# A change to a kernel

A Trainium2 kernel in raw Bass. Each change is traced through the code before it is run; then its result is given, and at the end why.

## The inputs

From the reference program:

~~~python
D_MODEL = 1024
BATCH = 1
SEQ = 256
DEPTH = 2
GRID_W = 64
CTX_LEN = 256
EPS = 1e-6
ROPE_THETA = 10000.0
F32 = jnp.float32
A_HEADS = 4
A_QK_DIM = 64
A_V_DIM = 2 * A_QK_DIM
A_WIDTH = A_HEADS * A_V_DIM
A_PROJ = 2 * (A_HEADS * 2 * A_QK_DIM) + A_WIDTH
Q_BLOCK = 128
B_HEADS = 8
B_HEAD = 64
B_WIDTH = B_HEADS * B_HEAD
B_DECAY_LORA = 64
B_AAA_LORA = 64
B_GATE_LORA = 128
B_GN_EPS = 64e-5
B_PROJ = 3 * B_WIDTH + B_DECAY_LORA + B_AAA_LORA + B_GATE_LORA
C_HEADS = 8
C_HEAD = 64
C_WIDTH = C_HEADS * C_HEAD
C_GROUPS = 2
C_REP = C_HEADS // C_GROUPS
C_STATE = 128
C_CONV = 5
C_CHUNK = 128
C_CONV_DIM = C_WIDTH + 2 * C_GROUPS * C_STATE
C_PROJ = C_WIDTH + C_CONV_DIM + 2 * C_HEADS
D_HEADS = 4
D_KEY = 64
D_VAL = 128
D_WIDTH = D_HEADS * D_VAL
D_GATE_LORA = 16
D_GATE_TAU = 16.0
D_CHUNK = 64
D_PROJ = 2 * D_HEADS * D_KEY + 2 * D_WIDTH + D_GATE_LORA
MLP_HIDDEN = 4 * D_MODEL
EVEN_IN = A_PROJ + B_PROJ
ODD_IN = C_PROJ + D_PROJ
MIX_WIDTH = A_WIDTH + B_WIDTH
def setup_inputs(seed=0):
    out = dict(first_inputs(seed))
    for name, value in second_inputs(seed + 1).items():
        if name != "x":
            out[name + "_2"] = value
    return out
def setup_inputs(seed=0):
    import zlib
    import numpy as np
    out = dict(_drawn_inputs(seed))
    spreads = {}
    factors = {'l0_norm1': 3.296,
     'l0_lam_q1': 4.634,
     'l0_lam_q2': 64.0,
     'l0_lam_k2': 4.171,
     'l0_subln': 10.654,
     'l0_w2_f': 8.0,
     'l0_w2_b': 8.0,
     'l0_a0': 8.0,
     'l0_k_k': 10.434,
     'l0_k_a': 3.922,
     'l0_lnx_w': 7.284,
     'l0_lnx_b': 43.844,
     'l1_conv_b': 6.772,
     'l1_d_skip': 200.0,
     'l1_ssm_norm': 28.752,
     'l1_gk_b_f': 8.0,
     'l1_gk_b_b': 8.0,
     'l1_gla_norm': 43.996,
     'sink_2': 8.0,
     'l0_norm2': 3.631,
     'l1_norm2': 5.185,
     'l1_dt_bias_f': 26.616,
     'l1_dt_bias_b': 29.624,
     'l1_a_log_b': 26.816,
     'l1_a_log_f': 8.0}
    for name, (base, spread) in spreads.items():
        noise = np.random.default_rng([zlib.crc32(name.encode()), seed]).standard_normal(out[name].shape)
        drawn = base * np.exp(spread * noise) if base else spread * noise
        out[name] = __import__('jax').numpy.asarray(drawn.astype(out[name].dtype))
    for name, factor in factors.items():
        out[name] = (out[name] * factor).astype(out[name].dtype)
    return out
~~~

## The kernel

This version passes the check below. Parts that the changes do not touch are left out, as marked.

~~~python
from contextlib import ExitStack
import numpy as np
import concourse.bass as bass
from concourse import mybir
F32 = mybir.dt.float32
F32R = mybir.dt.float32r
I32 = mybir.dt.int32
ALU = mybir.AluOpType
ACT = mybir.ActivationFunctionType
AX_X = mybir.AxisListType.X
P = 128
D = 1024
KT = D // P
LAT = 256
TOK = 512
CH = 128
NCH = TOK // CH
# ... lines 18 to 42 left out
def first_constants():
# ... lines 44 to 51 left out
    for n, (strict, incl) in enumerate(((j < i, j <= i), (j > i, j >= i))):
# ... lines 53 to 75 left out
def second_constants():
# ... lines 77 to 80 left out
    for n, m in enumerate((np.cos(ang), np.sin(ang))):
# ... lines 82 to 85 left out
    for n, m in enumerate((np.cos(ang), -np.sin(ang))):
# ... lines 87 to 108 left out
     ("g_pre_ffn_2", 16), ("g_post_ffn_2", 16)],
]
COL = {}
for _n, _tile in enumerate(ROWS):
    _r = 0
    for _name, _count in _tile:
# ... lines 115 to 121 stand in the diff
    def sem(self, what):
        s = self.nc.alloc_semaphore(f"{self.name}_{what}")
# ... lines 124 to 130 stand in the diff
        self.gpsimd, self.sync = self.block.gpsimd, self.block.sync
        return self
    def __exit__(self, *failed):
        self.block.__exit__(*failed)
        if failed[0]:
            return
# ... lines 137 to 140 left out
        self.net.cleared = self.sems
class Chain:
    def __init__(self, engine, sem):
        self.engine, self.sem, self.n = engine, sem, 0
    def __call__(self, step):
        self.n += 1
        step.then_inc(self.sem, 1)
        self.engine.wait_ge(self.sem, self.n)
# ... lines 149 to 166 left out
class Net:
    def __init__(self, nc, ctx, ins, out):
# ... lines 169 to 175 left out
        self.XT = sb("XT", [P, KT, TOK])
        self.HT = sb("HT", [P, KT, TOK])
        self.PT = sb("PT", [P, 32, TOK])
        self.OT = sb("OT", [P, KT, TOK])
# ... lines 180 to 187 left out
        self.DER = sb("DER", [P, 40])
# ... lines 189 to 198 left out
        self.SC = sb("SC", [P, 7900])
        self.HR, self.OR = (self.rounded(name, [P, KT, TOK]) for name in ("HT", "OT"))
        self.PR = self.rounded("PT", [P, 32, TOK])
        self.RINGR = self.rounded("RING", [P, SLOTS, KT * SW])
        self.SCR = self.rounded("SC", [P, 2 * KT * SW])
# ... lines 204 to 229 left out
def load_stage(net, first_weights):
    nc, ins = net.nc, net.ins
    rows = net.SC[:, 0:3 * P].rearrange("p (g m) -> p g m", m=P)
    tokens = net.PT[:, 0:2 * NCH, :].rearrange("p t m -> p (t m)").rearrange("p (t d) -> p t d", d=D)
    with Stage(net, "load") as st:
# ... lines 235 to 237 left out
        own = st.sem("dve_own")
        lam_exp, lam_sums, act_own = st.sem("lam_exp"), st.sem("lam_sums"), st.sem("act_own")
# ... lines 240 to 256 left out
        def _(act):
            n = 0
            for g, tile in enumerate(ROWS):
# ... lines 260 to 267 left out
            link = Chain(act, act_own)
            act.wait_ge(cols_ready, 3)
            for n, name in enumerate(("c", "c_ctx")):
# ... lines 271 to 274 left out
        def _(pool):
# ... lines 276 to 279 left out
            for n, name in enumerate(("l1_dt_bias_f", "l1_dt_bias_b", "l1_a_log_f", "l1_a_log_b",
                                      "l1_d_skip")):
                small.append((net.HEADROW[:, 8 * n:8 * n + 8], ins[name].partition_broadcast(P)))
            small.append((net.SINKROW[:, :], ins["sink_2"].rearrange("a b -> (a b)").partition_broadcast(P)))
            for n, name in enumerate(("l0_lam_q1", "l0_lam_k1", "l0_lam_q2", "l0_lam_k2")):
                small.append((net.LAMROW[:, n, :], ins[name].partition_broadcast(P)))
            for into, of in small:
                pool.dma_start(into, of).then_inc(smalls_in, 16)
# ... lines 288 to 295 left out
        def _(pe):
# ... lines 297 to 299 left out
            for g, tile in enumerate(ROWS):
# ... lines 301 to 312 left out
        def _(dve):
            link = Chain(dve, own)
            for g, tile in enumerate(ROWS):
# ... lines 316 to 323 left out
            nc.vector.tensor_scalar(net.DER[:, 0:14], mu, 0.5, None, ALU.mult)
            nc.vector.tensor_scalar(net.DER[:, 14:28], mu, -1.0, 1.0, ALU.mult, ALU.add)
            k_a = net.PAR[:, COL["l0_k_a"]:COL["l0_k_a"] + 4]
            nc.vector.tensor_scalar(net.DER[:, 28:32], k_a, -1.0, 1.0, ALU.mult, ALU.add)
            nc.vector.tensor_scalar(net.DER[:, 32:33], net.par("l0_subln"), 1.0 - LAM_INIT, None, ALU.mult)
# ... lines 329 to 334 left out
            nc.vector.tensor_reduce(net.LAM[:, 0:2], lam[:, :, 0, :], AX_X, ALU.add).then_inc(lam_sums, 1)
# ... lines 336 to 338 left out
def feed(net, sp, w, used, following, straight=False):
# ... lines 340 to 383 left out
def high_on_act(net, act, w, sems, x=None, take=None, straight=False):
# ... lines 385 to 403 left out
def low_on_dve(net, dve, w, sems, x=None, take=None, straight=False):
# ... lines 405 to 422 left out
def product_on_pe(net, pe, w, sems, x, widths, tile_free, straight=False):
# ... lines 424 to 454 left out
def modulation_stage(net, layer, w, following):
# ... lines 456 to 458 left out
    rows = net.SC[0:4, 0:SLOTS * SW].rearrange("p (s m) -> p s m", m=SW)
    with Stage(net, f"mod{layer}") as st:
        own, c_split, high_ready, split_ready = (st.sem("dve_own"), st.sem("c_split"), st.sem("high_ready"),
# ... lines 462 to 466 left out
        def _(sp):
            feed(net, sp, w, lambda i, s: (split_ready, SLOTS * i + s + 1), following)
# ... lines 469 to 518 left out
        def _(dve):
            link = Chain(dve, own)
# ... lines 521 to 533 left out
            link(nc.vector.tensor_tensor(net.MOD[:, :, :], columns_at,
                                         net.PAR[:, bias:bias + 48].unsqueeze(2).to_broadcast([P, 48, 2]), ALU.add))
            for h in range(2):
                gain = COL[f"l{layer}_norm{h + 1}"]
                link(nc.vector.scalar_tensor_tensor(net.AFF[:, h], net.MOD[:, 24 * h + 8:24 * h + 16, :], 1.0,
                                                    net.PAR[:, gain:gain + 8].unsqueeze(2).to_broadcast([P, KT, 2]),
                                                    ALU.add, ALU.mult))
        net.spent(w)
def ada_stage(net, layer, half, n):
    nc, square = net.nc, net.PT
    with Stage(net, f"ada{layer}{half}") as st:
        squared, summed, scaled = st.sem("squared"), st.sem("summed"), st.sem("scaled")
        rstd_ready, act_own = st.sem("rstd_ready"), st.sem("act_own")
        total, rstd = net.ps[0][:, 0:n], net.SC[:, 0:n]
        parts = [(0, 0)] + ([(1, LAT)] if n > LAT else [])
        @st.scalar
        def _(act):
            for t in range(KT):
                act.activation(square[:, t, 0:n], net.XT[:, t, 0:n], ACT.Square).then_inc(squared, 1)
            inverse_roots(act, Chain(act, act_own), rstd_ready, [(summed, 1, rstd, total, 1.0 / D, net.eps(EPS))])
            for t in range(KT):
                act.wait_ge(scaled, t + 1)
                for j, at in parts:
                    act.activation(net.HT[:, t, at:at + LAT], net.HT[:, t, at:at + LAT], ACT.Identity,
                                   bias=net.MOD[:, 24 * half + t, j:j + 1])
        @st.tensor
        def _(pe):
            for t in range(KT):
                pe.wait_ge(squared, t + 1)
                last = nc.tensor.matmul(total, net.const(C_ONES), square[:, t, 0:n], start=(t == 0), stop=(t == KT - 1))
            last.then_inc(summed, 1)
        @st.vector
        def _(dve):
            dve.wait_ge(rstd_ready, 1)
            for t in range(KT):
                for j, at in parts:
                    last = nc.vector.scalar_tensor_tensor(net.HT[:, t, at:at + LAT], net.XT[:, t, at:at + LAT],
                                                          net.AFF[:, half, t, j:j + 1], rstd[:, at:at + LAT],
                                                          ALU.mult, ALU.mult)
                last.then_inc(scaled, 1)
def project_stage(net, name, w, x, widths, dst, following, straight=False, dst_tile=lambda n: n):
# ... lines 575 to 578 left out
        def _(sp):
            feed(net, sp, w, lambda i, s: (sems.used[1], SLOTS * i + s + 1), following, straight)
        @st.tensor
        def _(pe):
            product_on_pe(net, pe, w, sems, x, widths, tile_free, straight)
        @st.scalar
        def _(act):
            for m in range(2):
                act.sem_inc(tile_free[m], SLOTS)
            def take(i, s, m):
                n = widths(i, s)
                act.wait_ge(sems.used[m], SLOTS * i + s + 1)
                act.activation(dst[:, dst_tile(2 * (SLOTS * i + s) + m), 0:n], net.ps[2 * s + m][:, 0:n],
                               ACT.Copy).then_inc(tile_free[m], 1)
            high_on_act(net, act, w, sems, x, take, straight)
        @st.vector
        def _(dve):
            low_on_dve(net, dve, w, sems, x, straight=straight)
# ... lines 597 to 603 left out
        def _(sp):
            feed(net, sp, w, lambda i, s: (sems.used[1], SLOTS * i + s + 1), following)
        @st.tensor
        def _(pe):
            product_on_pe(net, pe, w, sems, x, lambda i, s: n, raised)
        @st.scalar
        def _(act):
            for m in range(2):
                act.sem_inc(raised[m], SLOTS)
            def take(i, s, m):
                act.wait_ge(sems.used[m], SLOTS * i + s + 1)
                act.activation(hidden.whole[:, 2 * (SLOTS * i + s) + m, :], net.ps[2 * s + m][:, 0:n],
                               ACT.Relu).then_inc(raised[m], 1)
            high_on_act(net, act, w, sems, x, take)
# ... lines 618 to 635 left out
        def _(sp):
            feed(net, sp, w, lambda i, s: (sems.used[1], SLOTS * i + s + 1), following)
        @st.tensor
        def _(pe):
            product_on_pe(net, pe, w, sems, x, lambda i, s: n, tile_free)
        @st.scalar
        def _(act):
            high_on_act(net, act, w, sems, x)
        @st.vector
        def _(dve):
            for m in range(2):
                dve.sem_inc(tile_free[m], SLOTS)
            def take(i, s, m):
                dve.wait_ge(sems.used[m], SLOTS * i + s + 1)
                add_gated(net, 2 * (SLOTS * i + s) + m, net.ps[2 * s + m], 16, n)
            low_on_dve(net, dve, w, sems, x, take)
        net.spent(w)
def add_gated(net, tile, bank, gate, n):
    for j, at in ((0, 0), (1, LAT))[:n // LAT]:
        into = net.XT[:, tile, at:at + LAT]
        step = net.nc.vector.scalar_tensor_tensor(into, bank[:, at:at + LAT], net.MOD[:, gate + tile, j:j + 1], into,
                                                  ALU.mult, ALU.add)
# ... lines 658 to 664 left out
        def _(sp):
            feed(net, sp, w, lambda i, s: (sems.used[1], SLOTS * i + s + 1), following)
        @st.tensor
        def _(pe):
            deep_on_pe(net, pe, w, sems, x, n, tile_free)
        @st.scalar
        def _(act):
            high_on_act(net, act, w, sems)
        @st.vector
        def _(dve):
            for m in range(2):
                dve.sem_inc(tile_free[m], across)
            def take_last(i, s, m):
                if s % w.depth == w.depth - 1:
                    dve.wait_ge(sems.used[m], SLOTS * i + s + 1)
                    group = s // w.depth
                    take(2 * (across * i + group) + m, net.ps[2 * group + m]).then_inc(tile_free[m], 1)
            low_on_dve(net, dve, w, sems, take=take_last)
# ... lines 683 to 686 left out
        def _(sp):
            for s in range(w.first()):
                net.fetch(sp, w, 0, s)
def diff_prepare_stage(net):
    nc = net.nc
    values = net.SC[:, 0:2048].rearrange("p (t m) -> p t m", m=512)
    part = net.SC[:, 2048:2048 + 2 * LAT].rearrange("p (b m) -> p b m", m=LAT)
    with Stage(net, "diff_prepare") as st:
        rotated, added, turned, own = st.sem("rotated"), st.sem("added"), st.sem("turned"), st.sem("dve_own")
# ... lines 696 to 708 left out
        def _(act):
            for t in range(NCH):
                act.wait_ge(turned, t + 1)
                act.activation(values[:, t, :], net.ps[4 + t][:, :], ACT.Copy)
        @st.vector
        def _(dve):
            link = Chain(dve, own)
            for t in range(8):
                dve.wait_ge(rotated, t + 1)
                x = net.PT[:, t, 0:LAT]
                nc.vector.tensor_tensor(part[:, t % 2], net.ps[t % 4][:, 0:LAT], net.const(C_SINA, LAT),
                                        ALU.mult).then_inc(added, 1)
                link(nc.vector.tensor_tensor(x, x, net.const(C_COSA, LAT), ALU.mult))
                dve.wait_ge(added, t + 1)
# ... lines 723 to 728 stand in the diff
    mixed_t = net.SC[:, 5120:6144].rearrange("p (b k) -> p b k", b=2)
    stat = net.SC[:, 6144:6144 + 8 * 16].rearrange("p (u n) -> p u n", n=8)
    units = [(h, q) for h in range(4) for q in range(NCH)]
    first_key = lambda q: 0 if q < 2 else 2
    scale = 64 ** -0.5
    with Stage(net, "diff_attention") as st:
# ... lines 735 to 740 stand in the diff
                h, q = units[u]
                if u >= 2:
                    pe.wait_ge(exp_ready, 2 * (u - 1))
                k0 = first_key(q) * P
                for m in range(2):
                    rows = slice(64 * m, 64 * m + 64)
                    last = nc.tensor.matmul(net.ps[2 * (u % 2) + m][:, k0:TOK], net.PT[rows, h, P * q:P * q + P],
                                            net.PT[rows, 4 + h, k0:TOK], start=True, stop=True)
# ... lines 749 to 751 left out
            for u, (h, q) in enumerate(units):
# ... lines 753 to 770 left out
        def _(act):
            def exps(u):
# ... lines 773 to 776 left out
                for m in range(2):
                    act.activation(prob[:, u % 2, m, k0:TOK], net.ps[2 * (u % 2) + m][:, k0:TOK], ACT.Exp,
# ... lines 779 to 782 left out
            for u, (h, q) in enumerate(units):
# ... lines 784 to 787 left out
                act.activation(mixed_t[:, u % 2, k0:TOK], net.ps[4 + u % 2][:, k0:TOK],
# ... lines 789 to 792 left out
        def _(dve):
            link = Chain(dve, own)
            def maxima(u):
                k0 = first_key(units[u][1]) * P
                dve.wait_ge(scored, u + 1)
                for m in range(2):
                    link(nc.vector.reduce_max(stat[:, u, m:m + 1], net.ps[2 * (u % 2) + m][:, k0:TOK], AX_X))
# ... lines 800 to 803 left out
            for u, (h, q) in enumerate(units):
# ... lines 805 to 808 left out
                link(nc.vector.tensor_scalar(prob[:, u % 2, 1, k0:TOK], prob[:, u % 2, 1, k0:TOK],
# ... lines 810 to 812 left out
                nc.vector.scalar_tensor_tensor(mixed[:, u % 2, k0:TOK], prob[:, u % 2, 0, k0:TOK], stat[:, u, 4:5],
                                               prob[:, u % 2, 1, k0:TOK], ALU.mult, ALU.add).then_inc(mixed_ready, 1)
# ... lines 815 to 821 left out
def inverse_roots(act, own, ready, steps):
    for n, (sem, value, into, of, scale, eps) in enumerate(steps):
        act.wait_ge(sem, value)
        step = act.activation(into, of, ACT.Ln, scale=scale, bias=eps)
        if n + 1 < len(steps):
            step.then_inc(own.sem, 1)
            own.n += 1
    own(step)
    for _, _, into, _, _, _ in steps:
        act.activation(into, into, ACT.Exp, scale=-0.5).then_inc(ready, 1)
def group_norm_stage(net, name, groups, n, eps, adds=()):
    nc = net.nc
    with Stage(net, name) as st:
        squared, summed, rstd_ready = st.sem("squared"), st.sem("summed"), st.sem("rstd_ready")
        own, act_own = st.sem("dve_own"), st.sem("act_own")
        steps = [t for g in groups for t in zip(g[0], g[3])]
        @st.scalar
        def _(act):
            link = Chain(act, act_own)
            for src, square in steps:
                act.activation(square, src, ACT.Square).then_inc(squared, 1)
            inverse_roots(act, link, rstd_ready, [(summed, g + 1, squares[0], net.ps[g % 8][:, 0:n],
                                                   1.0 / (P * len(srcs)), net.eps(eps))
                                                  for g, (srcs, _, _, squares) in enumerate(groups)])
        @st.tensor
        def _(pe):
            at = 0
            for g, (srcs, _, _, squares) in enumerate(groups):
                for k, square in enumerate(squares):
                    at += 1
                    pe.wait_ge(squared, at)
                    last = nc.tensor.matmul(net.ps[g % 8][:, 0:n], net.const(C_ONES), square,
                                            start=(k == 0), stop=(k == len(squares) - 1))
                last.then_inc(summed, 1)
        @st.vector
        def _(dve):
            link = Chain(dve, own)
            for g, (srcs, dsts, gains, squares) in enumerate(groups):
                dve.wait_ge(rstd_ready, g + 1)
                for src, dst, gain in zip(srcs, dsts, gains):
                    last = nc.vector.scalar_tensor_tensor(dst, src, gain, squares[0], ALU.mult, ALU.mult)
                if adds:
                    link(last)
                for dst, x in zip(dsts, adds):
                    nc.vector.tensor_tensor(x, x, dst, ALU.add)
def rwkv_prepare_stage(net):
    nc = net.nc
# ... lines 869 to 904 stand in the diff
            for t in range(4):
                k = net.PT[:, k0 + t, :]
                dve.wait_ge(root_ready, t + 1)
                link(nc.vector.scalar_tensor_tensor(kk[:, t, :], k, net.par("l0_k_k", t), norm[:, t], ALU.mult, ALU.mult))
                dve.wait_ge(a_ready, t + 1)
                link(nc.vector.tensor_scalar(norm[:, t], b[:, t, :], net.par("l0_k_a", t), net.DER[:, 28 + t:29 + t],
                                             ALU.mult, ALU.add))
                link(nc.vector.tensor_tensor(k, k, norm[:, t], ALU.mult))
                link(nc.vector.tensor_tensor(b[:, t, :], b[:, t, :], kk[:, t, :], ALU.mult))
# ... lines 914 to 920 stand in the diff
            act.activation(net.PT[0:64, lora, :], net.PT[0:64, lora, :], ACT.Tanh).then_inc(tanh_ready, 1)
            act.activation(net.PT[:, gate, :], net.PT[:, gate, :], ACT.Sigmoid)
            for t in range(4):
                act.wait_ge(a_summed, t + 1)
                act.activation(b[:, t, :], net.ps[t][:, :], ACT.Sigmoid, bias=net.par("l0_a0", t)).then_inc(a_ready, 1)
            inverse_roots(act, link, root_ready, [(floor_ready, t + 1, norm[:, t], norm[:, t], 1.0, 0.0)
# ... lines 927 to 933 stand in the diff
            for t in range(4):
                pe.wait_ge(squared, t + 1)
                nc.tensor.matmul(net.ps[4 + t][:, :], net.const(C_BLK), square[:, t], start=True,
                                 stop=True).then_inc(normed, 1)
class RwkvMemory:
    def __init__(self, net):
# ... lines 940 to 942 left out
        self.kk, self.b = chunks(net.HT[:, 4:8, :]), chunks(net.PT[:, 26:30, :])
        self.kr = flat(net.PT[:, 0:8, :], 4096).rearrange("p (t c n m) -> p t c n m", t=4, c=NCH, n=2)
        self.bd, self.kd = chunks(net.PT[:, 8:12, :]), chunks(net.HT[:, 0:4, :])
        self.sig, self.cum = (net.SC[:, n:n + 2048].rearrange("p (t c m) -> p t c m", t=4, c=NCH) for n in (0, 2048))
        self.vtok = net.SC[:, 4096:6144].rearrange("p (c m) -> p c m", m=512)
        self.state = net.SC[:, 6144:6656].rearrange("p (t m) -> p t m", m=P)
        self.rhs, self.minus_u = net.SC[:, 6656:7168], net.SC[:, 7168:7680]
        small = net.SC[:, 7680:7680 + 64].rearrange("p (n t c) -> p n t c", n=4, t=4)
# ... lines 951 to 953 left out
        self.grams = [place.rearrange("p (h m) -> p h m", m=512) for place in (ring[:, 0:4096], net.SC[:, 0:4096])]
# ... lines 955 to 959 left out
def rwkv_decay_stage(net, d):
# ... lines 961 to 964 left out
    with Stage(net, f"rwkv_decay{d}") as st:
        summed, gated, cum_ready, exped, own = (st.sem("summed"), st.sem("gated"), st.sem("cum_ready"),
                                                st.sem("exped"), st.sem("dve_own"))
        turned, carry_ready = st.sem("turned"), st.sem("carry_ready")
        @st.tensor
        def _(pe):
            for t in range(4):
                nc.tensor.matmul(net.ps[t][:, :], net.LORA[0:64, d, P * t:P * t + P], net.PT[0:64, 24, :],
                                 start=True, stop=True).then_inc(summed, 1)
            if d == 0:
                for c in range(NCH):
                    for t in range(4):
                        last = nc.tensor.transpose(net.ps[4 + c][:, P * t:P * t + P], mem.v[:, t, c, :],
                                                   net.const(C_IDENT))
                    last.then_inc(turned, 1)
# ... lines 980 to 999 left out
        def _(dve):
            link = Chain(dve, own)
            ones = net.const(C_ONES)
            for t in range(4):
                dve.wait_ge(gated, t + 1)
                for c in range(NCH):
                    into, of = mem.cum[:, t, c, :], mem.sig[:, t, c, :]
                    if d:
                        into, of = into[:, ::-1], of[:, ::-1]
                    last = nc.vector.tensor_tensor_scan(into, ones, of, 0.0, ALU.mult, ALU.add)
# ... lines 1010 to 1017 left out
            for j in range(3):
                c, after = order[j], order[j + 1]
                link(nc.vector.tensor_tensor(mem.carry[:, :, j], mem.end[:, :, c], mem.mid[:, :, c], ALU.subtract))
                step = nc.vector.tensor_tensor(mem.carry[:, :, j], mem.carry[:, :, j], mem.mid[:, :, after], ALU.add)
# ... lines 1022 to 1029 left out
def rwkv_chunks_stage(net, d):
# ... lines 1031 to 1040 left out
    with Stage(net, f"rwkv_chunks{d}") as st:
# ... lines 1042 to 1049 left out
        own = st.sem("dve_own")
        @st.tensor
        def _(pe):
# ... lines 1053 to 1064 left out
            for j, c in enumerate(order):
# ... lines 1066 to 1125 left out
                if j < 3:
                    pe.wait_ge(tok_copied, 2 * (j + 1))
                    for h in EVEN_ODD:
                        t, rows = head(h)
                        into, v = net.ps[6][rows, 64 * t:64 * t + 64], slice(64 * h, 64 * h + 64)
                        nc.tensor.matmul(into, mem.ktok[:, v], mem.vtok[:, c, v], start=True, stop=False)
                        last = nc.tensor.matmul(into, mem.btok[:, v], mem.minus_u[:, v], start=False, stop=True)
                    last.then_inc(state_summed, 1)
                for h in range(8):
                    t, rows = head(h)
                    into, v = net.ps[7][rows, P * t:P * t + P], slice(64 * h, 64 * h + 64)
# ... lines 1137 to 1139 left out
                    nc.tensor.matmul(into, mem.vtok[:, c, v], gram[:, h, 384:512], start=(j == 0), stop=False)
                    last = nc.tensor.matmul(into, mem.minus_u[:, v], gram[:, h, 128:256], start=False, stop=True)
# ... lines 1142 to 1157 left out
        def _(act):
            for j in range(NCH):
# ... lines 1160 to 1171 left out
                if j < 3:
                    for n, (bank, part) in enumerate(((net.ps[4], mem.btok), (net.ps[5], mem.ktok))):
# ... lines 1174 to 1178 left out
        def _(dve):
            link = Chain(dve, own)
# ... lines 1181 to 1197 left out
            for j, c in enumerate(order):
# ... lines 1199 to 1211 left out
                if j < 3:
# ... lines 1213 to 1215 left out
                    sums = net.ps[6][:, 0:256].rearrange("p (t m) -> p t m", m=64)
# ... lines 1217 to 1221 left out
                    for o in (0, 64):
                        block = mem.state[o:o + 64, :, o:o + 64]
                        link(nc.vector.tensor_tensor(block, block, sums[o:o + 64], ALU.add))
# ... lines 1225 to 1228 left out
                else:
                    nc.vector.tensor_tensor(mem.out[:, :, c, :], mem.out[:, :, c, :], four(net.ps[7]),
                                            ALU.add).then_inc(out_taken, 1)
def rwkv_finish_stage(net):
# ... lines 1233 to 1238 left out
    with Stage(net, "rwkv_finish") as st:
# ... lines 1240 to 1242 left out
        root_ready, own, act_own = st.sem("root_ready"), st.sem("dve_own"), st.sem("act_own")
        bonus_used = st.sem("bonus_used")
        @st.gpsimd
        def _(pool):
            pool.tensor_tensor(rk[:, :, :], r, k, ALU.mult).then_inc(rk_ready, 1)
# ... lines 1248 to 1264 left out
        def _(act):
            link = Chain(act, act_own)
# ... lines 1267 to 1275 left out
        def _(dve):
            link = Chain(dve, own)
            for t in range(4):
                dve.wait_ge(mean_ready, t + 1)
                nc.vector.scalar_tensor_tensor(y[:, t, :], net.ps[t][:, :], -1.0 / 64, y[:, t, :], ALU.mult,
                                               ALU.add).then_inc(centred, 1)
            dve.wait_ge(squared, 4)
            for t in range(4):
                dve.wait_ge(root_ready, t + 1)
                link(nc.vector.tensor_tensor(y[:, t, :], y[:, t, :], rstd[:, t, :], ALU.mult))
                link(nc.vector.tensor_scalar(y[:, t, :], y[:, t, :], net.par("l0_lnx_w", t), net.par("l0_lnx_b", t),
                                             ALU.mult, ALU.add))
                dve.wait_ge(bonus_ready, t + 1)
                link(nc.vector.tensor_tensor(rstd[:, t, :], net.ps[t][:, :], v[:, t, :], ALU.mult))
                link(nc.vector.tensor_tensor(y[:, t, :], y[:, t, :], rstd[:, t, :], ALU.add))
                dve.wait_ge(gate_ready, t + 1)
                link(nc.vector.tensor_tensor(y[:, t, :], y[:, t, :], net.ps[4 + t][:, :], ALU.mult))
def odd_projection(w):
# ... lines 1294 to 1296 left out
    return (Weights(3, 0, lambda i, s: views[SLOTS * i + s]),
            lambda i, s: LAT if SLOTS * i + s in latents_only else TOK)
class SsdMemory:
    def __init__(self, net):
        sc = net.SC
# ... lines 1302 to 1305 left out
        self.acc = sc[:, 1600:2624].rearrange("p (b m) -> p b m", m=TOK)
# ... lines 1307 to 1311 left out
        ht = net.HT[:, :, :].rearrange("p t m -> p (t m)")
# ... lines 1313 to 1316 left out
def ssd_steps_stage(net):
    nc, mem = net.nc, SsdMemory(net)
    with Stage(net, "ssd_steps") as st:
        dt_raw, down_ready, own, act_own = st.sem("dt_raw"), st.sem("down_ready"), st.sem("dve_own"), st.sem("act_own")
# ... lines 1321 to 1326 left out
        def _(pe):
            for c in range(NCH):
                for kt in range(KT):
                    last = nc.tensor.matmul(net.ps[0][:, 16 * c:16 * c + 16], net.HT[:, kt, CH * c:CH * c + CH],
                                            net.WDG[:, kt, 0:16], start=(kt == 0), stop=(kt == KT - 1))
            last.then_inc(dt_raw, 1)
            for kt in range(KT):
                last = nc.tensor.matmul(net.ps[1][0:16, :], net.WDG[:, kt, 16:32], net.HT[:, kt, :],
# ... lines 1335 to 1344 left out
        def _(act):
            act.activation(mem.e_a, net.HEADROW[:, 16:32], ACT.Exp).then_inc(e_a_ready, 1)
            act.wait_ge(abs_ready, 1)
            act.activation(mem.e, mem.e, ACT.Exp, scale=-1.0).then_inc(e_ready, 1)
            act.wait_ge(down_ready, 1)
            act.activation(mem.gate_down, net.ps[1][0:16, :], ACT.Copy)
            act.wait_ge(cum_ready, 1)
            for into, of in ((mem.e_cum, mem.cum), (mem.e_tot, mem.tot), (mem.to_end, mem.to_end)):
                act.activation(into, of, ACT.Exp)
# ... lines 1354 to 1378 left out
def ssd_conv_stage(net):
    nc, mem = net.nc, SsdMemory(net)
    with Stage(net, "ssd_conv") as st:
        summed, silu_ready, turned, own = st.sem("summed"), st.sem("silu_ready"), st.sem("turned"), st.sem("dve_own")
        @st.vector
        def _(dve):
            link = Chain(dve, own)
            for t in range(8):
# ... lines 1387 to 1393 left out
                for k in (0, 1, 3, 4):
                    o = k - 2
                    to, of = slice(max(0, -o), LAT - max(0, o)), slice(max(0, o), LAT - max(0, -o))
# ... lines 1397 to 1412 left out
        def _(pe):
            pe.wait_ge(silu_ready, 6)
            for c in range(NCH):
                for n, (first, count) in enumerate(((4, 4), (8, 2))):
                    for t in range(count):
                        last = nc.tensor.transpose(net.ps[2 * c + n][:, P * t:P * t + P],
                                                   net.PT[:, first + t, CH * c:CH * c + CH], net.const(C_IDENT))
                    last.then_inc(turned, 1)
def ssd_scan_stage(net):
# ... lines 1422 to 1426 left out
    with Stage(net, "ssd_scan") as st:
# ... lines 1428 to 1432 left out
        served, served_used, own = st.sem("served"), st.sem("served_used"), st.sem("dve_own")
# ... lines 1434 to 1478 left out
        def _(pool):
            for c in range(2):
                for d in range(2):
                    pool.tensor_tensor(heads(mem.xdt[:, c, d, :]), heads(mem.xtok[:, c, :]),
                                       wide(mem.dt[:, c, 8 * d:8 * d + 8]), ALU.mult).then_inc(xdt_ready, 1)
        @st.scalar
        def _(act):
            for c in range(2):
                act.wait_ge(row_used, 4 * (c + 1))
                act.activation(mem.att[:, c], mem.att[:, c], ACT.Exp).then_inc(exp_ready, 1)
        @st.vector
        def _(dve):
# ... lines 1491 to 1500 left out
            for n, (d, c) in enumerate(updates):
# ... lines 1502 to 1508 left out
                else:
# ... lines 1510 to 1514 left out
                    nc.vector.tensor_tensor(mem.state[:, d, :], mem.state[:, d, :], net.ps[6 + d][:, :],
                                            ALU.add).then_inc(state_ready, 1)
                    to = serves[n][1]
                    dve.wait_ge(served, n - 1)
                    into = mem.y[:, to, :] if n < 4 else mem.part
# ... lines 1520 to 1542 left out
def ssd_gate_stage(net):
    nc, mem = net.nc, SsdMemory(net)
    with Stage(net, "ssd_gate") as st:
        turned, z_ready, own = st.sem("turned"), st.sem("z_ready"), st.sem("dve_own")
        @st.tensor
        def _(pe):
            for t in range(4):
                for c in range(2):
                    last = nc.tensor.transpose(net.ps[t][:, P * c:P * c + P], mem.y[:, c, P * t:P * t + P],
                                               net.const(C_IDENT))
                last.then_inc(turned, 1)
        @st.scalar
        def _(act):
            act.activation(net.PT[:, 0:4, 0:LAT], net.PT[:, 0:4, 0:LAT], ACT.Silu).then_inc(z_ready, 1)
        @st.vector
        def _(dve):
            link = Chain(dve, own)
            dve.wait_ge(z_ready, 1)
            for t in range(4):
                dve.wait_ge(turned, t + 1)
                link(nc.vector.scalar_tensor_tensor(net.OT[:, t, 0:LAT], net.PT[:, 4 + t, 0:LAT], net.DSKIP[:, t:t + 1],
                                                    net.ps[t][:, 0:LAT], ALU.mult, ALU.add))
                link(nc.vector.tensor_tensor(net.OT[:, t, 0:LAT], net.OT[:, t, 0:LAT], net.PT[:, t, 0:LAT], ALU.mult))
# ... lines 1566 to 1586 left out
def gla_gates_stage(net):
# ... lines 1588 to 1590 left out
    with Stage(net, "gla_gates") as st:
        gate_raw, low_ready, log_ready, turned = (st.sem("gate_raw"), st.sem("low_ready"), st.sem("log_ready"),
                                                  st.sem("turned"))
        own, act_own, shifted, exped = st.sem("dve_own"), st.sem("act_own"), st.sem("shifted"), st.sem("exped")
# ... lines 1595 to 1606 left out
        def _(act):
# ... lines 1608 to 1620 left out
            for d in range(2):
                qh, kh = ((64, 0), (0, 64))[d]
                lat = mem.shift[:, d, :, 0:2, :]
                act.wait_ge(shifted, 4 * d + 1)
# ... lines 1625 to 1627 left out
                act.wait_ge(shifted, 4 * d + 2)
# ... lines 1629 to 1631 left out
                act.wait_ge(shifted, 4 * d + 3)
# ... lines 1633 to 1635 left out
                act.wait_ge(shifted, 4 * d + 4)
                act.activation(mem.e_end[:, d], mem.e_end[:, d], ACT.Exp, scale=tau)
        @st.vector
        def _(dve):
            link = Chain(dve, own)
            ones = net.const(C_ONES)
            for d in range(2):
                for t in range(2):
                    dve.wait_ge(gate_raw, 2 * d + t + 1)
                    dve.wait_ge(act_own, 2 * d + t + 1)
# ... lines 1646 to 1651 left out
            for d in range(2):
                for t in range(2):
                    for c in range(NCH):
                        into, of = mem.cum[:, d, t, c, :], mem.low[:, d, t, CH * c:CH * c + CH]
                        if d:
                            into, of = into[:, ::-1], of[:, ::-1]
# ... lines 1658 to 1660 left out
            for d in range(2):
# ... lines 1662 to 1671 left out
                step.then_inc(shifted, 1)
                dve.wait_ge(exped, 6 * d + 2)
                for t in range(2):
# ... lines 1675 to 1679 left out
                    link(step) if t == 0 else step.then_inc(shifted, 1)
                dve.wait_ge(exped, 6 * d + 4)
                for t in range(2):
# ... lines 1683 to 1688 left out
                    link(step) if t == 0 else step.then_inc(shifted, 1)
                nc.vector.tensor_copy(mem.e_end[:, d], cum[:, :, :, end]).then_inc(shifted, 1)
# ... lines 1691 to 1695 left out
def gla_scan_stage(net):
# ... lines 1697 to 1701 left out
    with Stage(net, "gla_scan") as st:
# ... lines 1703 to 1705 left out
        y_ready, own = st.sem("y_ready"), st.sem("dve_own")
        @st.tensor
        def _(pe):
# ... lines 1709 to 1738 left out
            for h in range(4):
                t, rows = head(h)
                for c in range(2):
                    into = net.ps[4 + h][:, P * c:P * c + P]
# ... lines 1743 to 1750 left out
        def _(pool):
            pool.memset(mem.att, 0.0).then_inc(zeroed, 1)
        @st.scalar
        def _(act):
            for n in range(len(updates)):
                act.wait_ge(turned, n + 1)
                if n >= 2:
                    act.wait_ge(state_summed, n - 1)
                act.activation(mem.ktok[:, n % 2, :], net.ps[2 + n % 2][:, 0:256], ACT.Copy).then_inc(ktok_ready, 1)
        @st.vector
        def _(dve):
            link = Chain(dve, own)
            dve.wait_ge(zeroed, 1)
            for n, (d, c) in enumerate(units):
                tri = net.const((C_LE, C_GE)[d]).unsqueeze(1).to_broadcast([P, 2, P])
                whole, rest = ((slice(0, 64), slice(64, 128)), (slice(64, 128), slice(0, 64)))[d]
                for odd in range(2):
                    dve.wait_ge(att_raw, 2 * n + 2)
                    raw = net.ps[odd][:, 0:256].rearrange("p (h m) -> p h m", m=P)
                    into = mem.att[:, d, c, odd::2, :]
                    nc.vector.tensor_tensor(into[whole], raw[whole], tri[whole], ALU.mult).then_inc(att_ready, 1)
# ... lines 1772 to 1774 left out
            for n, (d, c, to) in enumerate(updates):
                sums = net.ps[2 + n % 2][:, 256:512].rearrange("p (t m) -> p t m", m=P)
                dve.wait_ge(state_summed, n + 1)
                if n < 2:
                    into = mem.state[:, d, 1 - d]
                    last = nc.vector.tensor_copy(into, sums)
                else:
                    into = mem.state[:, d, to]
# ... lines 1783 to 1794 left out
        def _(dve):
            for a, b in pairs:
                net.nc.vector.tensor_tensor(a, a, b, ALU.mult)
# ... lines 1798 to 1812 left out
def second_load_stage(net):
# ... lines 1814 to 1816 left out
    with Stage(net, "second_load") as st:
        const_in, memory_in, where_in, turned = (st.sem("const_in"), st.sem("memory_in"), st.sem("where_in"),
                                                 st.sem("turned"))
        own, reduced, sin_ready = st.sem("dve_own"), st.sem("reduced"), st.sem("sin_ready")
        @st.sync
        def _(sp):
            sp.dma_start(where, net.ins["positions_2"][0].partition_broadcast(P)).then_inc(where_in, 16)
            sp.dma_start(net.CONST[:, C_OVER:C_OVER + N_CONST2], net.ins["const_2"]).then_inc(const_in, 16)
            sp.dma_start(rows, net.ins["mem_2"][0].rearrange("(a p) d -> p a d", p=P)).then_inc(memory_in, 16)
        @st.tensor
        def _(pe):
            pe.wait_ge(memory_in, 16)
            for f in range(KT):
                for a in range(2):
                    last = nc.tensor.transpose(net.ps[f][:, P * a:P * a + P], rows[:, a, P * f:P * f + P],
                                               net.const(C_IDENT))
                last.then_inc(turned, 1)
        @st.scalar
        def _(act):
            for f in range(KT):
                act.wait_ge(turned, f + 1)
                act.activation(mem.memory[:, f, :], net.ps[f][:, 0:LAT], ACT.Copy)
            act.wait_ge(reduced, 2)
            act.activation(mem.sin, mem.angle, ACT.Sin)
            act.activation(mem.cos, mem.angle, ACT.Sin, scale=0.5).then_inc(sin_ready, 1)
# ... lines 1842 to 1861 left out
def second_prepare_stage(net, layer):
    nc, mem = net.nc, SecondMemory(net)
    with Stage(net, f"second_prepare{layer}") as st:
        rotated, added, turned, own = st.sem("rotated"), st.sem("added"), st.sem("turned"), st.sem("dve_own")
# ... lines 1866 to 1878 left out
        def _(act):
            for a in range(2):
                act.wait_ge(turned, a + 1)
                act.activation(mem.vtok[:, a, :], net.ps[4 + a][:, 0:P], ACT.Copy)
                act.activation(mem.mem_vtok[:, a, :], net.ps[4 + a][:, P:3 * P], ACT.Copy)
# ... lines 1884 to 1932 left out
def second_attention_stage(net, layer):
# ... lines 1934 to 1947 left out
    with Stage(net, f"attention{layer}") as st:
# ... lines 1949 to 1952 left out
        out_taken, own = st.sem("out_taken"), st.sem("dve_own")
# ... lines 1954 to 2053 left out
        def _(sp):
            feed(net, sp, w, lambda i, s: (sems.used[1], SLOTS * i + s + 1), following)
# ... lines 2056 to 2070 left out
        def _(act):
            for m in range(2):
                act.sem_inc(gate_free[m], 2)
            def take(i, s, m):
                if s % 2 == 0:
                    act.wait_ge(sems.used[m], SLOTS * i + s + 1)
                    act.activation(hidden.whole[:, 4 * i + s + m, :], net.ps[2 * s + m][:, 0:LAT],
                                   ACT.Silu).then_inc(gate_free[m], 1)
            high_on_act(net, act, w, sems, x, take)
# ... lines 2080 to 2103 left out
        def _(pe):
            for a in range(2):
                for f in range(KT):
                    last = nc.tensor.transpose(net.ps[2 * a + f // 4][:, P * (f % 4):P * (f % 4) + P],
                                               net.XT[:, f, P * a:P * a + P], net.const(C_IDENT))
                    if f % 4 == 3:
                        last.then_inc(turned, 1)
        @st.vector
        def _(dve):
            for n in range(4):
                dve.wait_ge(turned, n + 1)
                nc.vector.tensor_copy(rows[:, n // 2, 512 * (n % 2):512 * (n % 2) + 512], net.ps[n][:, :]).then_inc(copied, 1)
        @st.sync
        def _(sp):
            for a in range(2):
                sp.wait_ge(copied, 2 * (a + 1))
                sp.dma_start(net.out[0, P * a:P * a + P, :], rows[:, a, :]).then_inc(stored, 16)
            sp.wait_ge(stored, 32)
def program(nc, ins, out):
    with ExitStack() as ctx:
        net = Net(nc, ctx, ins, out)
# ... lines 2125 to 2138 left out
        HT, PT, OT = net.HT[:, :, :], net.PT[:, :, :], net.OT[:, :, :]
# ... lines 2140 to 2230 left out
~~~

## The check

Each version is built for the chip and then run in the instruction-level simulator with its race detector on. The run must end, and the outputs must be finite and agree with the reference within bounds. A version can fail by a data race, a semaphore race, a deadlock, NaN or inf, wrong values, a read of memory that it has not written, or a refusal by the build. The simulator fills memory that was never written with NaN and refuses most reads of bytes that still belong to an earlier tile. The race detector takes semaphore waits and drains, with what follows from them, as order. Queue order serves between TensorE's matmuls and transposes, except in the row-tile case below; on another engine it does not order a compute instruction's write after an earlier compute instruction's read, whatever the distance. It also counts as data races, when nothing orders them, two engines on one PSUM bank and 32-partition quadrant, reads included; two matmuls from different row tiles of one tiling mode into one bank and quadrant; and two Pool instructions in which different Q7 cores both read or both write the same 16 partitions, the cores being counted from each operand's start partition. A wait on an engine's compute instruction covers its earlier compute instructions. Most reads of SBUF or PSUM bytes last written under another tensor's name are refused, padding included.

## Change 1, to the kernel above

~~~diff
--- before.py
+++ after.py
@@ -115,7 +115,6 @@
         COL[_name] = P * _n + _r
         _r += _count
     assert _r <= P
-STAGES = ["start"]
 class Stage:
     def __init__(self, net, name):
         self.net, self.nc, self.name, self.sems = net, net.nc, name, []
@@ -124,7 +123,6 @@
         self.sems.append(s)
         return s
     def __enter__(self):
-        STAGES.append(self.name)
         self.block = self.nc.Block(name=self.name, no_gpsimd_drain=True)
         self.block.__enter__()
         self.scalar, self.vector, self.tensor = self.block.scalar, self.block.vector, self.block.tensor
@@ -723,6 +721,7 @@
                 link(nc.vector.tensor_tensor(x, x, part[:, t % 2], ALU.add))
 def diff_attention_stage(net):
     nc = net.nc
+    near = [net.HT[:, t, :] for t in range(KT)] + [net.PT[:, t, :] for t in range(26, 32)]
     values = net.SC[:, 0:2048].rearrange("p (t m) -> p t m", m=512)
     prob = net.SC[:, 2048:4096].rearrange("p (b m k) -> p b m k", b=2, m=2)
     mixed = net.SC[:, 4096:5120].rearrange("p (b k) -> p b k", b=2)
@@ -735,6 +734,23 @@
         scored, max_ready, exp_ready = st.sem("scored"), st.sem("max_ready"), st.sem("exp_ready")
         mixed_ready, turned, turned_copied = st.sem("mixed_ready"), st.sem("turned"), st.sem("turned_copied")
         out_ready, out_taken, own = st.sem("out_ready"), st.sem("out_taken"), st.sem("dve_own")
+        near_ready, pool_own = st.sem("near_ready"), st.sem("pool_own")
+        @st.gpsimd
+        def _(pool):
+            link = Chain(pool, pool_own)
+            by_part = lambda v: v.rearrange("p (s m) -> p s m", m=LAT)
+            for t, sums in enumerate(near):
+                f = net.PT[:, 12 + t, :]
+                of, into = by_part(f), by_part(sums)
+                pool.tensor_tensor(into[:, :, 1:LAT - 1], of[:, :, 0:LAT - 2], of[:, :, 2:LAT],
+                                   ALU.add).then_inc(near_ready, 1)
+                pool.tensor_copy(into[:, :, 0:1], of[:, :, 1:2]).then_inc(near_ready, 1)
+                pool.tensor_copy(into[:, :, LAT - 1:LAT], of[:, :, LAT - 2:LAT - 1]).then_inc(near_ready, 1)
+                pool.wait_ge(near_ready, 3 * (t + 1))
+                link(pool.tensor_scalar(f, f, net.DER[:, 14 + t:15 + t], None, ALU.mult))
+                link(pool.tensor_scalar(sums, sums, net.DER[:, t:t + 1], None, ALU.mult))
+                last = pool.tensor_tensor(f, f, sums, ALU.add)
+            link(last)
         @st.tensor
         def _(pe):
             def score(u):
@@ -869,36 +885,16 @@
     r0, k0, lora, gate = 12, 16, 24, 25
     kk = net.HT[:, 4:8, :]
     b = net.PT[:, 26:30, :]
-    near = net.SC[:, 0:7 * TOK].rearrange("p (t m) -> p t m", m=TOK)
     square = net.SC[:, 3584:3584 + 2048].rearrange("p (t m) -> p t m", m=TOK)
     norm = net.SC[:, 5632:5632 + 2048].rearrange("p (t m) -> p t m", m=TOK)
     with Stage(net, "rwkv_prepare") as st:
-        near_ready, shifted, own = st.sem("near_ready"), st.sem("shifted"), st.sem("dve_own")
-        act_own = st.sem("act_own")
+        own, act_own = st.sem("dve_own"), st.sem("act_own")
         tanh_ready, a_summed, a_ready = st.sem("tanh_ready"), st.sem("a_summed"), st.sem("a_ready")
         squared, normed, floor_ready, root_ready = (st.sem("squared"), st.sem("normed"), st.sem("floor_ready"),
                                                     st.sem("root_ready"))
-        @st.gpsimd
-        def _(pool):
-            for lot in range(2):
-                if lot:
-                    pool.wait_ge(shifted, 7)
-                f = net.PT[:, r0 + 7 * lot:r0 + 7 * lot + 7, :].rearrange("p t (s m) -> p (t s) m", m=LAT)
-                s = near[:, :, :].rearrange("p t (s m) -> p (t s) m", m=LAT)
-                pool.tensor_tensor(s[:, :, 1:LAT - 1], f[:, :, 0:LAT - 2], f[:, :, 2:LAT], ALU.add).then_inc(near_ready, 1)
-                pool.tensor_copy(s[:, :, 0:1], f[:, :, 1:2]).then_inc(near_ready, 1)
-                pool.tensor_copy(s[:, :, LAT - 1:LAT], f[:, :, LAT - 2:LAT - 1]).then_inc(near_ready, 1)
         @st.vector
         def _(dve):
             link = Chain(dve, own)
-            for lot in range(2):
-                dve.wait_ge(near_ready, 3 * (lot + 1))
-                for t in range(7 * lot, 7 * lot + 7):
-                    f = net.PT[:, r0 + t, :]
-                    link(nc.vector.tensor_scalar(f, f, net.DER[:, 14 + t:15 + t], None, ALU.mult))
-                    nc.vector.scalar_tensor_tensor(f, near[:, t - 7 * lot, :], net.DER[:, t:t + 1], f,
-                                                   ALU.mult, ALU.add).then_inc(shifted, 1)
-            dve.wait_ge(shifted, 14)
             for t in range(4):
                 dve.wait_ge(normed, t + 1)
                 nc.vector.tensor_scalar(norm[:, t], net.ps[4 + t][:, :], 1e-24, None, ALU.max).then_inc(floor_ready, 1)
@@ -914,7 +910,6 @@
         @st.scalar
         def _(act):
             link = Chain(act, act_own)
-            act.wait_ge(shifted, 14)
             for t in range(4):
                 act.activation(square[:, t], net.PT[:, k0 + t, :], ACT.Square,
                                scale=net.par("l0_k_k", t)).then_inc(squared, 1)
@@ -927,7 +922,6 @@
                                                   for t in range(4)])
         @st.tensor
         def _(pe):
-            pe.wait_ge(shifted, 14)
             for t in range(4):
                 nc.tensor.matmul(net.ps[t][:, :], net.LORA[64:128, 0, P * t:P * t + P], net.PT[64:128, lora, :],
                                  start=True, stop=True).then_inc(a_summed, 1)
~~~

### Trace

1. The hunks in order.
- Hunks 1 and 2 remove the list `STAGES` and its append in `Stage.__enter__`.
- Hunk 3 adds `near`, 14 views of [128, 512]: `HT[:, 0..7]`, then `PT[:, 26..31]`.
- Hunk 4 adds `near_ready`, `pool_own` and a Pool block to `diff_attention`. It reads and writes `PT[:, 12..25]` and `near`, and reads `DER[:, 0:28]`.
- Hunk 5 removes from `rwkv_prepare` the `near` view of `SC`, the semaphores `near_ready` and `shifted`, the Pool block, the DVE shift loop and `dve.wait_ge(shifted, 14)`.
- Hunks 6 and 7 remove `act.wait_ge(shifted, 14)` and `pe.wait_ge(shifted, 14)`.

2. `STAGES`. No printed line uses the name outside the two removed lines. Any other use would be in lines left out, which are not guessed at.

3. Operands. Every Pool operand is fp32 in SBUF over 128 partitions starting at partition 0, so each Q7 core keeps its own 16 partitions in every instruction. None is in PSUM. `by_part` turns [128, 512] into [128, 2, 256]. The add covers columns 1..254 from 0..253 and 2..255, which is 254 elements on each side. The copies fill columns 0 and 255. All of `sums` is written before it is scaled, so no unwritten byte is read. Names stay `HT` and `PT`. `PT[:, 12..25]` comes from the projection: EVEN_IN is 1536 + 1792 = 3328 = 26 tiles, so tiles 0..25 are written and 26..31 are spare.

4. Values. The old code computed f = f·DER[14+t] + near·DER[t]. The new code forms the same two products and adds them. For t = 0 the scalars are columns 14 and 0; for t = 13 they are 27 and 13, inside the ranges written by `load_stage`. The arithmetic agrees.

5. Pool order, trip t = 0. `f` is PT 12 and `sums` is HT 0. Three instructions read `f`, write `sums` and increment `near_ready` to 3. `pool.wait_ge(near_ready, 3)` orders them before the in-place scaling of `f`, which closes that write-after-read. The first `link` increments `pool_own` to 1 and waits; the second goes to 2 and waits. `last = pool.tensor_tensor(f, f, sums, ALU.add)` therefore follows both scalings. It carries no increment on this trip.

6. Does the unsignalled `last` of trip 0 clash with trip 1? It touches PT 12 and HT 0. Trip 1 reads PT 13 and writes HT 1, so the bytes are disjoint. At t = 8, `f` is PT 20 and `sums` is PT 26, with a wait for 27, while the `last` of t = 7 touches PT 19 and HT 7. At t = 13, `f` is PT 25, `sums` is PT 31 and the wait is for 42. No `sums` buffer is used twice, and 26..31 never overlaps 12..25. The three first instructions of a trip write disjoint columns and only share reads from the same cores.

7. Semaphore counts. Each wait on `near_ready` is for the total issued so far, 3(t+1), and the next trip's increments come after that wait, so no other increments can meet it. `pool_own` runs 1..28 in the loop, and `link(last)` after the loop attaches 29 to the final add and waits. `last` has no earlier increment attached. Under the check's rule a wait on a compute instruction covers the engine's earlier compute instructions, so all 14 adds are complete at the wait for 29.

8. Removed waits. `shifted` ≥ 14 held DVE, ACT and PE until the shift was done; `near_ready` and `shifted` ≥ 7 guarded the reused `SC` buffer, which is gone. What now orders Pool's writes of PT 12..25 before `square[:, t]` reads PT 16..19, Tanh and Sigmoid read PT 24 and 25, and PE reads `PT[64:128, lora]`? The block is opened with `no_gpsimd_drain=True`, so no Pool drain is available at the stage's end. `link(last)` stands in for it: the Pool queue reaches the end of the block only after its last write has signalled. The rest of `__exit__` is left out. The same boundary must order Pool's scratch use of HT 4..7 and PT 26..29 before `kk` and `b` are written, and the wait for 29 covers those accesses too.

9. Did a removed wait carry another order inside `rwkv_prepare`? ACT writes Tanh into `PT[0:64, lora]` while PE reads `PT[64:128, lora]`, which are disjoint partitions. PE's second loop waits on `squared`. ACT's Sigmoid into `b` waits on `a_summed`. DVE begins with `dve.wait_ge(normed, t + 1)`, and its write `tensor_tensor(k, k, norm[:, t])` follows `root_ready`, which follows ACT's reads of `k`. `shifted` was incremented only by DVE over the shift, so it ordered nothing among these accesses.

10. Other engines in `diff_attention`. PE's printed matmul reads `PT[rows, h]` and `PT[rows, 4 + h]`, tiles 0..7. In the printed lines ACT and DVE work on `prob`, `mixed`, `mixed_t` and `stat` in `SC[2048:6272]` and on PSUM. Pool touches none of these. Is `HT` or PT 26..31 the destination of the attention output? The lines that take the output (815 to 821) are left out. The printed code has `rwkv_prepare` writing `kk` into HT 4..7 and `RwkvMemory` placing `kd` in HT 0..3 and `b` in PT 26..29, before the mixer's output projection. An attention result kept there would be destroyed in the passing version, so those tiles hold nothing live after attention. Only PT 30 and 31 are not shown reused, and no printed line of this stage names them.

11. Is the old content of `HT` still needed? It comes from the `ada_stage` output that feeds the projection. The order of stages in `program` is left out. All eight tiles are overwritten by the RWKV stages, whose inputs PT 12..25 come from that projection. Whether those tiles are projected before `diff_attention` rests on the unseen order; the printed `project_stage` signature allows a `dst_tile` mapping but shows no split call.

12. Liveness. Pool waits only on its own increments, each issued before its wait, so no cycle can form. The Trainium skill, "SBUF — State Buffer", says DVE and GpSimd lock a shared port pair per instruction; the loser blocks until the other finishes, which costs time only. The stage gains two semaphores, `rwkv_prepare` loses two, and no memory is added.

13. Weighing. No step found a fault in the printed lines. The riskiest new access is Pool's write of PT 12..25, read in `rwkv_prepare` by ACT, PE and DVE with the `shifted` waits gone and no Pool drain; `link(last)` closes it. The unseen output destination, stage order and stage exit remain the residual risk, and a data race would be their likeliest form. The forecast is a pass.

Verdict before the run: it passes the check (chance of passing: 80 in 100).

### Result

The version passed the check.

## Why change 1 passed

A near version failed with a data race:

~~~text
RaceCondition: Single-core race (core 0)
READ(PT_51) without proper synchronization with prior op WRITE(PT_51) which is Pool instruction #114, but this READ is only synchronized with Pool instructions through #113.
Prior Instruction I-1958 :  PL TensorTensor wait:S[diff_attention_pool_own]>=28 out=[dt.float32@PT_51_set+12800:[[16384, 128], [1, 512]]] in=[dt.float32@PT_51_set+12800:[[16384, 128], [1, 512]], dt.float32@PT_51_set+15872:[[16384, 128], [1, 512]]] op=AluOpType.add 
Current Instruction I-2656 : ACT Activation out=[dt.float32@PT_51_set+12800:[[16384, 128], [1, 512]]] in=[dt.float32@PT_51_set+12800:[[16384, 128], [1, 512]], 0, 1, 0] func=ActivationFunctionType.Sigmoid 
~~~

From that version to this one:

~~~diff
--- before.py
+++ after.py
@@ -750,5 +750,6 @@
                 link(pool.tensor_scalar(f, f, net.DER[:, 14 + t:15 + t], None, ALU.mult))
                 link(pool.tensor_scalar(sums, sums, net.DER[:, t:t + 1], None, ALU.mult))
-                pool.tensor_tensor(f, f, sums, ALU.add)
+                last = pool.tensor_tensor(f, f, sums, ALU.add)
+            link(last)
         @st.tensor
         def _(pe):
~~~

The change moves the token shift onto Pool in `diff_attention` and drops every `wait_ge(shifted, 14)` from `rwkv_prepare`. Only the stage boundary then orders Pool's writes of PT 12..25 before their readers, and the block is opened with `no_gpsimd_drain=True`. The deciding rule is the check's: semaphore waits and drains give order, and a wait on an engine's compute instruction covers its earlier compute instructions. The adds of trips 0..12 are covered by the next trip's wait on `near_ready`; the add of trip 13 has no next trip. `link(last)` gives it increment 29 of `pool_own` and a wait.

The near version lacks that line. Its message names the pair. I-1958 is the Pool add that waits for `pool_own` ≥ 28 (2 × 14 links), writes offset 12800 = 25 × 512, tile 25, and reads offset 15872 = 31 × 512, the last `near` view. I-2656 is `act.activation(net.PT[:, gate, :], net.PT[:, gate, :], ACT.Sigmoid)` with `gate` = 25, synchronized through Pool instruction #113 while the add is #114. In the kernel before the change DVE wrote that tile and `act.wait_ge(shifted, 14)` protected the Sigmoid. The Trainium skill, "Trainium Architecture — The Big Picture", agrees: engines synchronize only through semaphores, so the unsignalled add is a hazard on a chip too (not run there).

The trace in hindsight. Step 8 decided it, on the counts of step 7: 28 links in the loop, 29 at `link(last)`, matching the wait for 28 on I-1958. Steps 2, 8, 10 and 11 rested on left-out lines: other uses of `STAGES`, the rest of `__exit__`, the destination of the attention output, the stage order. The simulator pass settles these for the check: no conflict on `HT` or PT 26..31 was reported and the values agree. The near run settles step 8's doubt about the exit: the boundary carried Pool's order through #113, the last instruction waited on, and not to #114.

To carry over. When work moves onto Pool in a block opened with `no_gpsimd_drain=True` and the readers' waits in a later stage are removed, check that the final Pool instruction of the last loop trip carries an increment that is waited on, or is followed by an explicit drain, before the block ends.
